# A change to a kernel

A Trainium2 kernel in raw Bass. Each change is traced through the code before it is run; then its result is given, and at the end why.

## The inputs

From the reference program:

~~~python
D_MODEL = 1024
BATCH = 1
SEQ = 512
DEPTH = 2
DEC_BATCH = 8
DEC_SEQ = 1
PAST_LEN = 512
PAGE_SIZE = 128
N_EVEN = (DEPTH + 1) // 2
N_ODD = DEPTH // 2
RMS_EPS = 1e-6
NEG = -1e30
HEAD_DIM = 64
A_HEADS = 8
A_WIDTH = A_HEADS * HEAD_DIM
A_BRANCHES = ((128, 1), (512, 4), (2048, 16))
A_MAX_WINDOW = 2048
A_KEYS = 128
A_BLOCK = 128
POOL_WINDOWS = (2, 4, 8, 16)
POOL_GROUPS = 4
POOL_WIDTH = D_MODEL - A_WIDTH
POOL_GROUP_DIM = POOL_WIDTH // POOL_GROUPS
POOL_HIST = max(POOL_WINDOWS) - 1
EVEN_IN = 3 * A_WIDTH + POOL_WIDTH
EVEN_MIX = A_WIDTH + POOL_WIDTH
GDN_HEADS = 8
GDN_DK = 128
GDN_DV = 128
GDN_QK = GDN_HEADS * GDN_DK
GDN_VW = GDN_HEADS * GDN_DV
GDN_CONV_CH = 2 * GDN_QK + GDN_VW
CONV_WIDTH = 4
GDN_CHUNK = 64
ODD_IN = GDN_CONV_CH + GDN_VW + 2 * GDN_HEADS
FFN_HIDDEN = -(-8 * D_MODEL // (3 * 256)) * 256
kernel_name = 'hybrid_dilated_pool_gdn_decoder_step'
F32 = jnp.float32
~~~

The reference program's inputs, by name, type and shape:

~~~text
x_prompt: float32 [1, 512, 1024]
x_sample: float32 [8, 1, 1024]
state_a_k: float32 [1, 8, 512, 8, 64]
state_a_v: float32 [1, 8, 512, 8, 64]
state_pool: float32 [1, 8, 15, 512]
state_conv: float32 [1, 8, 3, 3072]
state_gdn: float32 [1, 8, 8, 128, 128]
norm_mix: float32 [2, 1024]
norm_ffn: float32 [2, 1024]
w_in_a: float32 [1, 1024, 2048]
w_out_a: float32 [1, 1024, 1024]
w_pool: float32 [1, 4, 128, 128]
pool_scale: float32 [1, 512]
w_in_c: float32 [1, 1024, 4112]
w_conv_c: float32 [1, 4, 3072]
a_log_c: float32 [1, 8]
dt_bias_c: float32 [1, 8]
norm_out_c: float32 [1, 128]
w_out_c: float32 [1, 1024, 1024]
w_ffn_gate: float32 [2, 1024, 2816]
w_ffn_up: float32 [2, 1024, 2816]
w_ffn_down: float32 [2, 2816, 1024]
norm_final: float32 [1024]
~~~

## The kernel

This version passes the check below. Parts that the changes do not touch are left out, as marked.

~~~python
import math
from contextlib import ExitStack
import concourse.bass as bass
import numpy as np
from concourse import mybir
F32 = mybir.dt.float32
F32R = mybir.dt.float32r
ALU = mybir.AluOpType
ACT = mybir.ActivationFunctionType
AX = mybir.AxisListType
P = 128
D_MODEL = 1024
SEQ = 512
NS = 8
T = SEQ + NS
TH = T // 2
KD = D_MODEL // P
HEADS = 8
HD = 64
A_W = HEADS * HD
PAST = 512
POOL_HIST = 15
POOL_WINDOWS = (2, 4, 8, 16)
QB = SEQ // P
FFN = 2816
FT = FFN // P
PARTS = (8, 8, 6)
GH = 8
CONV = 4
# ... lines 30 to 37 left out
N_IN_A = 0
N_OUT_A = N_IN_A + 16
N_FFN0 = N_OUT_A + KD
N_FFN = 2 * FT + KD * len(PARTS)
N_IN_C = N_FFN0 + N_FFN
# ... lines 43 to 45 left out
BLOCK = KD * P
IN_A_TILES = [4 * r + t for r in (3, 2, 1, 0) for t in range(4)]
C_ID = 0
# ... lines 49 to 88 left out
def decode_table():
    dist = [PAST - t for t in range(PAST - KEYS_A, PAST)] + [PAST - 4 * r for r in range(KEYS_B)] + [0]
    rows = [[8.0 * (log_count(d) - slope(h) * d) for d in dist] for _ in range(NS) for h in range(HEADS)]
    return np.asarray(rows, np.float32)
def pool_table():
    rows = [[1.0 / min(t + 1, w) for t in range(SEQ)] + [1.0 / w] * NS for w in POOL_WINDOWS]
    return np.broadcast_to(np.asarray(rows, np.float32).reshape(1, -1), (P, len(rows) * T)).copy()
def select_table():
    return np.repeat(np.eye(NS, dtype=np.float32), P, 1)
# ... lines 98 to 107 left out
    def done(self, name, instruction):
        assert self.names[name] == self.n % len(self.names), (name, self.n)
        self.n += 1
        instruction.then_inc(self.sem, 1)
def build(nc, a, o):
    ctx = ExitStack()
    with ctx:
        def sem(name):
            return ctx.enter_context(nc.semaphore(name))
        def sb(name, cols, dt=F32, stack=ctx):
            shape = [P, *cols] if isinstance(cols, (list, tuple)) else [P, cols]
            return stack.enter_context(nc.sbuf_tensor(name, shape, dt))
# ... lines 120 to 123 left out
        wconv = sb("wconv", [CONV, 3 * GH])
# ... lines 125 to 128 left out
        w_hi = sb("w_hi", [2, BLOCK], F32R)
        w_lo = sb("w_lo", [2, BLOCK], F32R)
# ... lines 131 to 137 left out
        h_hi = sb("h_hi", [KD, T], F32R)
        h_lo = sb("h_lo", [KD, T], F32R)
# ... lines 140 to 143 left out
        with ExitStack() as s:
# ... lines 145 to 151 left out
            prod = sb("prod", [2, A_W], F32, s)
# ... lines 153 to 176 left out
        with ExitStack() as s:
            zc = sb("zc", [3, CONV - 1 + T], F32, s)
            y = sb("y", [3, T], F32, s)
            delta = sb("delta", G_END, F32, s)
            chist = sb("chist", [3 * GH, NS, CONV - 1], F32, s)
            cprod = sb("cprod", [3 * GH, NS], F32, s)
            rows = sb("rows", T, F32, s)
            acol = sb("acol", 4, F32, s)
            tokcols = sb("tokcols", [QB, 64], F32, s)
            z_rows = sb("z_rows", [3, P], F32, s)
            with ExitStack() as s1:
                wab_hi = sb("wab_hi", [KD, 64], F32R, s1)
                wab_lo = sb("wab_lo", [KD, 64], F32R, s1)
                crow = sb("crow", 3 * GH * P, F32, s1)
                ctmp = sb("ctmp", [3 * GH, NS], F32, s1)
                wab_raw = sb("wab_raw", [KD, 2 * GH], F32, s1)
                wab_pad = sb("wab_pad", [KD, 64], F32, s1)
                ab = sb("ab", T, F32, s1)
# ... lines 195 to 235 left out
        acc = ctx.enter_context(nc.psum_tensor("acc", [P, 4, 512], F32))
        aux = ctx.enter_context(nc.psum_tensor("aux", [P, 4, 512], F32))
# ... lines 238 to 254 left out
        ident = const[:, C_ID:C_ID + P]
# ... lines 256 to 263 left out
        w_hi_made, w_lo_made = sem("w_hi_made"), sem("w_lo_made")
        acc_full = sem("acc_full")
        acc_read = sem("acc_read")
        h_hi_made, h_lo_made, sq_made, ss_added = (sem(n) for n in ("h_hi_made", "h_lo_made", "sq_made", "ss_added"))
        ss_clear, ss_full, ln_made, rstd_made = (sem(n) for n in ("ss_clear", "ss_full", "ln_made", "rstd_made"))
        silu_made, gu_made, g_hi_made, g_lo_made = (sem(n) for n in ("silu_made", "gu_made", "g_hi_made", "g_lo_made"))
# ... lines 270 to 272 left out
        delta_in, crow_in, wab_in, acol_in, s_read, s_stored, st_stored, zr_stored = (
# ... lines 274 to 333 left out
        for g in range(4):
            pool_att += [f"run{g}{n}{x}" for n in range(g + 1) for x in "ab"] + [f"mean{g}", f"pool{g}"]
# ... lines 336 to 346 stand in the diff
            "pe": ["tail_q", "tail_k"],
            "act": ["tap_q", "tap_k", "silu_q", "silu_k", "silu_g"],
            "dve": ["z_q"] + taps("q") + ["z_k"] + taps("k"),
        }.items()}
        ga = {e: Steps(sem(f"heads_a_{e}"), n) for e, n in {
            "pe": ["gc", "beta", "ss_q", "tail_v", "ss_k", "kk", "t_turned", "p1", "t1", "p2", "u1", "t2", "p3", "u2", "t3",
# ... lines 353 to 360 left out
        gb = {e: Steps(sem(f"heads_b_{e}"), n) for e, n in {
# ... lines 362 to 375 left out
        def _(sp):
            def load(n, slot, src, kt=KD):
                if not isinstance(n, int) or n >= 2:
                    sp.wait_ge(w_lo_made, n - 1)
                sp.dma_start(w_raw[:, slot, 0:kt * P].rearrange("p (k m) -> p k m", m=P), src).then_inc(w_loaded[slot], 16)
            for b in range(QB):
                sp.dma_start(x_tok[:, b], a["x_prompt"][0, b * P:(b + 1) * P, :]).then_inc(x_in[b], 16)
# ... lines 383 to 388 left out
            sp.wait_ge(acc_full, N_OUT_A)
            sp.dma_start(o["pool_sample"][0, :, 0:POOL_HIST - 1, :], a["state_pool"][0, :, 1:POOL_HIST, :]).then_inc(copied, 16)
            sp.dma_start(o["conv_sample"][0, :, 0:CONV - 2, :], a["state_conv"][0, :, 1:CONV - 1, :]).then_inc(copied, 16)
            def cached(dst, src, b0, signal):
                cache = src[0, b0:b0 + 4].rearrange("b t h d -> t b (h d)")
                sp.dma_start(dst[:, :, 0, :], cache[PAST - KEYS_A:PAST]).then_inc(signal, 16)
                sp.dma_start(dst[0:KEYS_B, :, 1, :], cache[0:PAST - KEYS_A:4]).then_inc(signal, 16)
            def own_row(dst, r, b0, signal):
                for b in range(4):
                    sp.dma_start(dst[KEYS_B:KEYS_B + 1, b, 1, :], z_tok[b0 + b:b0 + b + 1, r, :]).then_inc(signal, 16)
            sp.wait_ge(at["dve"].sem, at["dve"].at("z_kept"))
# ... lines 400 to 403 left out
            sp.wait_ge(at["dve"].sem, at["dve"].at("sum_b3"))
            cached(ck, a["state_a_k"], 4, ck2_in)
            own_row(ck, 1, 4, self2_in)
            sp.wait_ge(at["dve"].sem, at["dve"].at(f"sum_b{NS - 1}"))
# ... lines 408 to 433 left out
            def turn(it, ahead=None, a_on=True, b_on=True):
# ... lines 435 to 452 left out
                if b_on:
                    sp.wait_ge(b_dve.sem, b_dve.at(f"s{QB - 1}", it - 2))
                    sp.dma_start(gdn_prompt, state[:]).then_inc(st_stored, 16)
                if ahead:
                    load(N_IN_C + 4 * it + 5, 1, ahead[1])
                if b_on:
                    sp.wait_ge(b_dve.sem, b_dve.at("s_new", it - 2))
                    sp.dma_start(gdn_sample, s_in[:]).then_inc(s_stored, 16)
# ... lines 461 to 474 left out
            for b in range(QB + 1):
                sp.wait_ge(fin["dve"].sem, fin["dve"].at(f"y_tok{b}"))
                if b < QB:
                    sp.dma_start(o["y_prompt"][0, b * P:(b + 1) * P, :], y_tok[:, b]).then_inc(y_stored, 16)
                else:
                    sp.dma_start(o["y_sample"].rearrange("b t d -> (b t) d"), y_tok[0:NS, b]).then_inc(y_stored, 16)
            sp.wait_ge(y_stored, 16 * (QB + 1))
            sp.wait_ge(stored, 16 * 5)
            for q in range(2):
                sp.wait_ge(k_stored[q], 32)
            sp.wait_ge(copied, 16 * (2 * NS + 2))
            sp.wait_ge(s_stored, 16 * GH)
            sp.wait_ge(st_stored, 16 * GH)
            sp.wait_ge(zr_stored, 32 * GH)
        @block.tensor
        def _(pe):
            def product(n, slot, kt, xh, xl, hi_at=None, lo_at=None):
                if not isinstance(n, int) or n >= 2:
                    pe.wait_ge(acc_read, n - 1)
                pe.wait_ge(w_hi_made, n + 1)
                for part, (w, x, ready) in enumerate(((w_hi, xh, hi_at), (w_hi, xl, lo_at), (w_lo, xh, None))):
                    if part == 2:
                        pe.wait_ge(w_lo_made, n + 1)
                    for k in range(kt):
                        if ready:
                            pe.wait_ge(*ready(k))
                        for b in range(2):
                            last = nc.tensor.matmul(acc[:, 2 * slot + b, 0:TH], w[:, slot, k * P:(k + 1) * P],
                                                    x[:, k, b * TH:(b + 1) * TH], start=part == 0 and k == 0,
                                                    stop=part == 2 and k == kt - 1)
                last.then_inc(acc_full, 1)
            def norm_sum(k):
                pe.wait_ge(ss_added, KD * (k + 1))
                for b in range(2):
                    mm = nc.tensor.matmul(aux[:, b, 0:TH], ones, ssum[:, b * TH:(b + 1) * TH], start=True, stop=True)
                mm.then_inc(ss_full, 1)
# ... lines 511 to 520 stand in the diff
                        product(base + 2 * i, 0, kt, g_hi, g_lo, lambda j: (g_hi_made, g_base + j + 1), lambda j: (g_lo_made, g_base + j + 1))
                        product(base + 2 * i + 1, 1, kt, g_hi, g_lo)
                    base += KD
                    g_base += kt
# ... lines 525 to 530 left out
            for m in range(KD):
                tr = nc.tensor.transpose(aux[:, 2, m * NS:(m + 1) * NS], xs_tok[0:NS, m * P:(m + 1) * P], ident[0:NS, 0:NS])
            U.done("xs", tr)
            for m in range(KD):
                if m >= 2:
                    pe.wait_ge(up["dve"].sem, up["dve"].at(f"x{m - 2}"))
                for b in range(QB):
                    if m == 0:
                        pe.wait_ge(x_in[b], 16)
# ... lines 540 to 546 stand in the diff
                pe.wait_ge(dve_at.sem, dve_at.at(("u_kept", "histT", "v_kept0", "v_kept1")[t]))
                for b in range(QB):
                    tr = nc.tensor.transpose(aux[:, 2 + t % 2, b * P:(b + 1) * P], zT[:, 8 + t, b * P:(b + 1) * P], ident)
                A.done(f"v_turned{t}", tr)
            def turn_k(t):
                pe.wait_ge(acc_read, 9 + t)
# ... lines 553 to 556 left out
                for b in range(QB):
                    tr = nc.tensor.transpose(aux[:, 2 + t % 2, b * P:(b + 1) * P], zT[:, 4 + t, b * P:(b + 1) * P], ident)
                A.done(f"k_turned{t}", tr)
            def pool_product(g):
                pe.wait_ge(at["pool"].sem, at["pool"].at(f"pool{g}"))
                pe.wait_ge(dve_at.sem, dve_at.at(f"tail_p{g}"))
                if g == 0:
                    pe.wait_ge(pool_in, 32)
                    pe.wait_ge(rstd_made, 1)
                else:
                    pe.wait_ge(dve_at.sem, dve_at.at(f"pool_lo{g - 1}"))
                for b in range(2):
                    mm = nc.tensor.matmul(auxv(0)[:, b], wpool[:, g], pooled[:, g % 2, b * TH:(b + 1) * TH], start=True, stop=True)
# ... lines 570 to 575 stand in the diff
                    for t in range(4):
                        tr = nc.tensor.transpose(aux[0:POOL_HIST + NS, 2, t * P:(t + 1) * P], zT[:, 12 + t, SEQ - POOL_HIST:T], ident)
                    A.done("u_turned", tr)
                    pe.wait_ge(hist_in, 16)
                    for g in range(4):
                        tr = nc.tensor.transpose(aux[:, 3, g * 120:(g + 1) * 120], hist_rows[0:120, g * P:(g + 1) * P], ident[0:120, 0:120])
# ... lines 582 to 588 left out
            pe.wait_ge(acc_read, 16)
            for r in range(3):
                for t in range(4):
                    tr = nc.tensor.transpose(acc[0:NS, r, t * P:(t + 1) * P], zT[:, 4 * r + t, SEQ:T], ident)
# ... lines 593 to 603 left out
            def turn_probs(h, b):
# ... lines 605 to 613 left out
                for k in range(b + 1):
                    tr = nc.tensor.transpose(aux[:, 2, k * P:(k + 1) * P], prob[:, h % 2, off + k * P:off + (k + 1) * P], ident)
# ... lines 616 to 658 left out
            for h in range(HEADS + 1):
# ... lines 660 to 667 left out
                if h:
                    weigh(h - 1, QB - 1)
                    if h % 2 == 0:
                        t = h // 2 - 1
                        pe.wait_ge(dve_at.sem, dve_at.at(f"o{h - 1}"))
                        for b in range(QB):
                            tr = nc.tensor.transpose(aux[:, 2, b * P:(b + 1) * P], o_tok[:, b], ident)
                        A.done(f"o_turned{t}", tr)
            pe.wait_ge(act_at.sem, act_at.all())
            pe.wait_ge(dve_at.sem, dve_at.all())
            for n in range(KD):
# ... lines 679 to 692 stand in the diff
                pe.wait_ge(h_lo_made, KD * 3)
                for k in range(KD):
                    for b in range(2):
# ... lines 696 to 720 stand in the diff
                ha, hb = it - 1, it - 2
                def wait(steps, name, h):
                    pe.wait_ge(steps.sem, steps.at(name, h))
                def weights_product(j):
                    if g_on and (a_on or j >= 12):
                        if j == 6 and a_on:
                            wait(ga["dve"], "z_v", ha)
                        if j in (12, 18):
                            wait(gg["dve"], "z_q" if j == 12 else "z_k", it)
                        product_sixth(N_IN_C + 4 * it + j // 6, j // 6 % 2, j % 6)
                def tail_rows(stage, h, name, n, zslot, slot):
                    pe.wait_ge(acc_read, n + 1)
# ... lines 733 to 741 left out
                def turned(name, bank, src):
                    for c in range(QB):
                        tr = nc.tensor.transpose(aux[:, bank, c * P:(c + 1) * P], src(c), ident)
# ... lines 745 to 770 left out
                def chunk_k(c):
                    if b_on:
                        wait(gb["dve"], f"s{c - 1}", hb)
                        B.done(f"ks{c}", nc.tensor.matmul(aux[:, 2, 0:P], kbg[:, c * P:(c + 1) * P], state[:], start=True, stop=True))
                def chunk_v(c):
                    if b_on:
                        if c:
                            wait(gb["dve"], f"r{c}", hb)
# ... lines 779 to 881 left out
                if a_on:
                    if b_on:
                        wait(gb["dve"], "s_new", hb)
# ... lines 885 to 902 left out
            for e in ("dve", "act"):
                pe.wait_ge(gb[e].sem, gb[e].all(GH))
# ... lines 905 to 910 left out
            for b in range(QB + 1):
                rows_b = P if b < QB else NS
                pe.wait_ge(fd.sem, fd.at(f"y{KD - 1}") if b < 2 else fd.at(f"y_tok{b - 2}"))
                for m in range(KD):
                    tr = nc.tensor.transpose(acc[0:rows_b, m // 4 + 2 * (b % 2), (m % 4) * P:(m % 4 + 1) * P], y_fin[:, m, b * P:b * P + rows_b], ident)
                Z.done(f"y{b}", tr)
        @block.scalar
        def _(act):
            def convert(n, slot, turn):
                act.wait_ge(w_loaded[slot], 16 * turn + 16)
                if not isinstance(n, int) or n >= 2:
                    act.wait_ge(acc_full, n - 1)
                nc.scalar.activation(w_hi[:, slot], w_raw[:, slot], ACT.Copy).then_inc(w_hi_made, 1)
            def gamma(k, m):
                return column(par, KD * NORM_ROWS[k] + m)
            def norm_tile(k, m, slot, x_sem, x_at):
# ... lines 927 to 930 left out
                if k < 4:
                    nc.scalar.activation(h_hi[:, m], xT[:, m], ACT.Copy, scale=gamma(k, m)).then_inc(h_hi_made, 1)
                nc.scalar.activation(sq[:, slot], xT[:, m], ACT.Square).then_inc(sq_made, 1)
            def norm_factor(k):
                nc.scalar.preload_act_table_set("natural_log_exp_and_others")
                act.wait_ge(ss_full, k + 1)
                nc.scalar.activation(halves(rstd), auxv(0), ACT.Ln, bias=eps_col, scale=1.0 / D_MODEL).then_inc(ln_made, 1)
# ... lines 938 to 955 stand in the diff
                        for s in range(2):
                            n = base + 2 * i + s
                            if not last:
                                convert(n + 1, 1 - s, base // 2 + i + s)
                            if part == 2:
                                norm_tile(k + 1, 2 * i + s, s, acc_read, n + 1)
# ... lines 962 to 975 left out
            nc.scalar.preload_act_table_set("natural_log_exp_and_others")
            convert(0, 0, 0)
# ... lines 978 to 987 stand in the diff
                        act.wait_ge(pe_at.sem, pe_at.at(f"pooled{x}"))
                        A.done(name, nc.scalar.activation(halves(g_hi[:, 4 + x]), auxv(0), ACT.Copy, scale=par[:, 40 + x:41 + x]))
# ... lines 990 to 1020 left out
            for n in range(KD):
                convert(N_OUT_A + n + 1, (n + 1) % 2, (N_OUT_A + n + 1) // 2)
# ... lines 1023 to 1033 stand in the diff
            R.done("exp_sp", nc.scalar.activation(abt[32:40, 1], abt[32:40, 1], ACT.Exp))
            act.wait_ge(R.sem, R.at("exp_sp"))
            R.done("ln_sp", nc.scalar.activation(abt[32:40, 1], abt[32:40, 1], ACT.Ln, bias=one_col[32:40]))
            R.done("exp_a", nc.scalar.activation(acol[32:40, 2:3], acol[32:40, 0:1], ACT.Exp))
            G, A, B = gg["act"], ga["act"], gb["act"]
            def turn(it, g_on, a_on, b_on):
# ... lines 1040 to 1050 left out
                def v_new(c):
                    if b_on:
                        wait(gb["pe"], f"v{c}", hb)
                        if c:
                            wait(gb["pe"], f"s{c - 1}", hb)
                        B.done(f"v{c}", nc.scalar.activation(vnew[:], aux[:, 2, P:2 * P], ACT.Copy))
                def last_tap(stage, name, r, h, zslot, n):
                    act.wait_ge(acc_read, n + 1)
# ... lines 1059 to 1061 left out
                def silu(stage, name, h, out):
                    wait(ga["dve"] if name == "v" else gg["dve"], f"tap_{name}3", h)
# ... lines 1064 to 1076 left out
                if a_on:
                    wait(gg["act"], "silu_k", ha)
# ... lines 1079 to 1111 left out
                if b_on:
                    wait(B, "oT", hb)
                    wait(gb["dve"], "do", hb)
                    B.done("o_sq", nc.scalar.activation(osq, yo[:], ACT.Square))
                to_t(3)
                if b_on:
                    wait(gb["pe"], "osum", hb)
                    B.done("o_ln", nc.scalar.activation(halves(ors), auxv(1), ACT.Ln, bias=eps_col, scale=1.0 / P))
                    wait(B, "o_ln", hb)
# ... lines 1121 to 1129 left out
                if a_on:
                    wait(ga["dve"], "kbg", ha)
                    if b_on:
                        wait(gb["pe"], "dx", hb)
# ... lines 1134 to 1137 left out
                if b_on:
                    wait(gb["dve"], "og", hb)
                    apart(act)
                    B.done("g_hi", nc.scalar.activation(g_hi[:, hb], yo[:], ACT.Copy))
                if g_on:
                    act.wait_ge(acc_read, n0 + 3)
# ... lines 1144 to 1159 left out
        def _(dve):
            def convert(n, slot):
                dve.wait_ge(w_hi_made, n + 1)
                nc.vector.tensor_tensor(w_lo[:, slot], w_raw[:, slot], w_hi[:, slot].bitcast(F32), ALU.subtract).then_inc(w_lo_made, 1)
            def norm_tile(k, m, x_sem=None, x_at=None):
# ... lines 1165 to 1167 left out
                nc.vector.scalar_tensor_tensor(h_lo[:, m], xT[:, m], column(par, KD * NORM_ROWS[k] + m), h_hi[:, m].bitcast(F32),
                                               ALU.mult, ALU.subtract).then_inc(h_lo_made, 1)
            def add_to_stream(n, m, slot):
                dve.wait_ge(acc_full, n + 1)
                nc.vector.tensor_tensor(halves(xT[:, m]), accv(slot), halves(xT[:, m]), ALU.add).then_inc(acc_read, 1)
            def scaled(out, n, slot):
# ... lines 1174 to 1184 stand in the diff
                        dve.wait_ge(silu_made, g + 1)
                        dve.wait_ge(acc_read, n + 2)
# ... lines 1187 to 1192 stand in the diff
                        for s in range(2):
                            convert(base + 2 * i + s + 1, 1 - s)
                            add_to_stream(base + 2 * i + s, 2 * i + s, s)
                            if part == 2:
# ... lines 1197 to 1208 left out
            U.done("wconv", nc.vector.tensor_copy(wconv[:].rearrange("p i t -> p (i t)"), aux[:, 3, 64:160]))
# ... lines 1210 to 1213 left out
                U.done(f"x{m}", nc.vector.tensor_copy(xT[:, m, 0:SEQ], aux[:, m % 2]))
            dve.wait_ge(U.sem, U.all())
# ... lines 1216 to 1221 stand in the diff
                w = POOL_WINDOWS[g]
                A.done(f"tail{g}", nc.vector.tensor_reduce(tail[:], histT[:, g, :, POOL_HIST - (w - 1):POOL_HIST], AX.X, ALU.add))
                dve.wait_ge(A.sem, A.at(f"tail{g}"))
                A.done(f"tail_sum{g}", nc.vector.tensor_tensor(tail[:], tail[:], zT[:, 12 + g, SEQ:T], ALU.add))
                dve.wait_ge(A.sem, A.at(f"tail_sum{g}"))
                if g >= 2:
                    dve.wait_ge(pe_at.sem, pe_at.at(f"pooled{g - 2}"))
# ... lines 1229 to 1235 stand in the diff
                    A.done("u_kept", nc.vector.tensor_copy(u_tok[0:23], aux[0:23, 2]))
                    dve.wait_ge(pe_at.sem, pe_at.at("hist_turned"))
# ... lines 1238 to 1252 left out
            def samples(h, b):
                if (h, b) in spread_at:
# ... lines 1255 to 1263 left out
                    for x in range(2):
                        if n:
                            dve.wait_ge(A.sem, A.at(f"sum_{'ab'[x]}{n - 1}"))
                        A.done(f"prod_{'ab'[x]}{n}", nc.vector.tensor_tensor(prod[0:ext[x], x], acc[0:ext[x], n % 2], ck[0:ext[x], n % 4, x], ALU.mult))
                    for x in range(2):
                        dve.wait_ge(A.sem, A.at(f"prod_{'ab'[x]}{n}"))
                        A.done(f"sum_{'ab'[x]}{n}", nc.vector.tensor_reduce(
                            dec_s[0:ext[x], x, n * HEADS:(n + 1) * HEADS], prod[0:ext[x], x].rearrange("p (h d) -> p h d", d=HD), AX.X, ALU.add))
# ... lines 1272 to 1333 left out
            for n in range(KD):
                convert(N_OUT_A + n + 1, (n + 1) % 2)
                add_to_stream(N_OUT_A + n, n, n % 2)
                norm_tile(1, n)
            ffn(1, N_FFN0, 0)
# ... lines 1339 to 1360 stand in the diff
            R.done("beta1", nc.vector.tensor_scalar(abt[0:8, 0], abt[0:8, 0], 1.0, None, ALU.add))
            own(R, "beta1")
            own(ppool, "rows_zero")
            R.done("beta", nc.vector.reciprocal(rows[0:8], abt[0:8, 0]))
            dve.wait_ge(acol_in, 32)
            R.done("dt", nc.vector.tensor_scalar(abt[32:40, 0], ab[32:40], acol[32:40, 1:2], None, ALU.add))
            own(R, "dt")
            R.done("abs", nc.vector.scalar_tensor_tensor(abt[32:40, 1], abt[32:40, 0], -1.0, abt[32:40, 0], ALU.mult, ALU.min))
            own(pact, "ln_sp")
            R.done("sp", nc.vector.scalar_tensor_tensor(abt[32:40, 2], abt[32:40, 0], 0.0, abt[32:40, 1], ALU.max, ALU.add))
            own(pact, "exp_a")
            R.done("nega", nc.vector.tensor_scalar(acol[32:40, 3:4], acol[32:40, 2:3], -1.0, None, ALU.mult))
            own(R, "nega")
# ... lines 1374 to 1381 stand in the diff
                ha, hb = it - 1, it - 2
                n0 = N_IN_C + 4 * it
                def wait(steps, name, h):
                    dve.wait_ge(steps.sem, steps.at(name, h))
                def chunk_col(row):
                    return tokcols[:, :, bass.ds(row + ha, 1)].to_broadcast([P, QB, P])
                def chunks(x):
                    return x[:, 0:SEQ].rearrange("p (c m) -> p c m", m=P)
                def conv(stage, name, r, h, zslot, taps=range(CONV - 1)):
                    if taps[0] == 0:
                        wait(ga["act"] if name == "v" else gg["act"], f"tap_{name}", h)
# ... lines 1393 to 1398 left out
                def rows_out(stage, name, r, h, slot):
                    wait(ga["pe"] if name == "v" else gg["pe"], f"tail_{name}", h)
# ... lines 1401 to 1419 left out
                def new_state(c):
                    if not b_on:
                        return
                    wait(gb["pe"], f"s{c}", hb)
                    if c == 0:
                        B.done("s0", nc.vector.tensor_copy(state[:], aux[:, 2, 2 * P:3 * P]))
                    else:
                        wait(B, f"s{c - 1}", hb)
                        B.done(f"s{c}", nc.vector.scalar_tensor_tensor(state[:], state[:], sm[:, 6, c:c + 1], aux[:, 2, 2 * P:3 * P], ALU.mult, ALU.add))
                def residue(c):
                    if b_on:
                        wait(gb["pe"], f"ks{c}", hb)
# ... lines 1432 to 1440 left out
                if a_on:
                    wait(ga["pe"], "beta", ha)
# ... lines 1443 to 1493 left out
                if b_on:
# ... lines 1495 to 1497 left out
                    wait(B, "dv", hb)
                    B.done("dqk", nc.vector.tensor_tensor(sm[:, 3], sm[:, 2], aux[:, 2, 2 * NS:3 * NS], ALU.mult))
                    wait(B, "dqk", hb)
# ... lines 1501 to 1508 left out
                if b_on:
                    wait(gb["pe"], "dv_turned", hb)
# ... lines 1511 to 1514 left out
                if b_on:
                    wait(B, "d_rows", hb)
# ... lines 1517 to 1524 left out
                if b_on:
                    wait(gb["pe"], "outer", hb)
                    wait(gb["pool"], "s_decayed", hb)
                    B.done("s_new", nc.vector.tensor_tensor(s_in[:].rearrange("p b m -> p (b m)"), s_in[:].rearrange("p b m -> p (b m)"),
                                                            aux[:, 2:4].rearrange("p a t -> p (a t)"), ALU.add))
                if b_on:
                    wait(gb["act"], "o_rs", hb)
                    B.done("on", nc.vector.scalar_tensor_tensor(yo[:], yo[:], par[:, 44:45], ors, ALU.mult, ALU.mult))
                    wait(B, "on", hb)
# ... lines 1534 to 1555 left out
                if g_on:
                    convert(n0 + 4, 0)
                if b_on:
# ... lines 1559 to 1564 stand in the diff
            with dve.Fori(2, GH) as it:
                turn(it, True, True, True)
            turn(GH, False, True, True)
            turn(GH + 1, False, False, True)
            with dve.Fori(0, KD // 2) as i:
# ... lines 1570 to 1575 left out
            dve.wait_ge(rstd_made, 5)
            dve.wait_ge(acc_read, N_ALL)
# ... lines 1578 to 1584 left out
        def _(pool):
            def add_squares(k):
                if k:
                    pool.wait_ge(ss_full, k)
                nc.gpsimd.memset(ssum[:], 0.0).then_inc(ss_clear, 1)
                pool.wait_ge(ss_clear, k + 1)
                def add(i):
                    for s in range(2):
                        before = KD * k + 2 * i + s
                        pool.wait_ge(sq_made, before + 1)
                        if k or s or not isinstance(i, int):
                            pool.wait_ge(ss_added, before)
                        nc.gpsimd.tensor_tensor(ssum[:], ssum[:], sq[:, s], ALU.add).then_inc(ss_added, 1)
                add(0)
                with pool.Fori(1, KD // 2) as i:
                    add(i)
# ... lines 1601 to 1611 left out
            for g in range(4):
                pool.wait_ge(acc_read, g + 1)
                src = zT[:, 12 + g]
                for n in range(g + 1):
                    dst, s = run[:, n % 2], 1 << n
# ... lines 1617 to 1640 left out
            pool.wait_ge(acc_full, N_OUT_A + 1)
            for q in range(2):
                pool.wait_ge(k_stored[q], 32)
            pool.wait_ge(stored, 16 * 5)
            pool.dma_start(delta[:], a["delta_table"]).then_inc(delta_in, 16)
            pool.dma_start(crow[0:3 * NS], a["state_conv"][0].rearrange("b i c -> (b i) c")).then_inc(crow_in, 16)
# ... lines 1647 to 1662 stand in the diff
            def turn(it, a_on, b_on):
                ha, hb = it - 1, it - 2
                def wait(steps, name, h):
# ... lines 1666 to 1670 left out
                if a_on:
                    if b_on:
                        wait(ga["pe"], "beta", hb)
# ... lines 1674 to 1687 left out
                if b_on:
                    pool.wait_ge(s_read, 16 * hb + 16)
                    wait(gb["pe"], "dx", hb)
# ... lines 1691 to 1727 left out
~~~

## The check

Each version is built for the chip and then run in the instruction-level simulator with its race detector on. The run must end, and the outputs must be finite and agree with the reference within bounds. A version can fail by a data race, a semaphore race, a deadlock, NaN or inf, wrong values, a read of memory that it has not written, or a refusal by the build. The simulator fills memory that was never written with NaN and refuses most reads of bytes that still belong to an earlier tile. The race detector takes semaphore waits and drains, with what follows from them, as order. Queue order serves between TensorE's matmuls and transposes, except in the row-tile case below; on another engine it does not order a compute instruction's write after an earlier compute instruction's read, whatever the distance. It also counts as data races, when nothing orders them, two engines on one PSUM bank and 32-partition quadrant, reads included; two matmuls from different row tiles of one tiling mode into one bank and quadrant; and two Pool instructions in which different Q7 cores both read or both write the same 16 partitions, the cores being counted from each operand's start partition. A wait on an engine's compute instruction covers its earlier compute instructions. Most reads of SBUF or PSUM bytes last written under another tensor's name are refused, padding included.

## Change 1, to the kernel above

~~~diff
--- before.py
+++ after.py
@@ -336,11 +336,11 @@
         at = {e: Steps(sem(f"mix_{e}"), n) for e, n in
               {"pe": pe_att, "dve": dve_att, "act": act_att, "pool": pool_att}.items()}
         pre = {e: Steps(sem(f"pre_{e}"), n) for e, n in {
-            "pe": ["chist0", "chist1", "ab", "rows_turned"],
+            "pe": ["ab", "chist0", "chist1", "rows_turned"],
             "act": ["wab_hi", "exp_b", "exp_sp", "ln_sp", "exp_a"],
-            "dve": ["wab_lo", "chist0", "chist1", "prod0", "prod1", "sum1", "prod2", "sum2", "ab",
-                    "beta1", "beta", "dt", "abs", "sp", "nega", "g", "cum", "tokcols"],
-            "pool": ["zc", "wab_zero", "wab_pad_b", "wab_pad_a", "rows_zero", "ip_ones"],
+            "dve": ["wab_lo", "ab", "beta1", "beta", "dt", "abs", "sp", "nega", "g", "cum",
+                    "chist0", "chist1", "prod0", "prod1", "sum1", "prod2", "sum2", "tokcols"],
+            "pool": ["wab_zero", "wab_pad_b", "wab_pad_a", "rows_zero", "zc", "ip_ones"],
         }.items()}
         taps = lambda r: [f"tap_{r}{i}" for i in range(4)]
         gg = {e: Steps(sem(f"heads_g_{e}"), n) for e, n in {
@@ -511,10 +511,12 @@
             def normed(k):
                 return {"hi_at": lambda kt: (h_hi_made, KD * k + kt + 1), "lo_at": lambda kt: (h_lo_made, KD * k + kt + 1)}
             def ffn(k, base, g_base):
+                product(base, 0, KD, h_hi, h_lo, **normed(k))
                 norm_sum(k)
-                for kt in PARTS:
-                    with pe.Fori(0, kt) as i:
-                        product(base + 2 * i, 0, KD, h_hi, h_lo, **normed(k))
+                product(base + 1, 1, KD, h_hi, h_lo)
+                for part, kt in enumerate(PARTS):
+                    with pe.Fori(0 if part else 1, kt) as i:
+                        product(base + 2 * i, 0, KD, h_hi, h_lo)
                         product(base + 2 * i + 1, 1, KD, h_hi, h_lo)
                     base += 2 * kt
                     with pe.Fori(0, KD // 2) as i:
@@ -540,7 +542,6 @@
                     tr = nc.tensor.transpose(aux[:, m % 2, b * P:(b + 1) * P], x_tok[:, b, m * P:(m + 1) * P], ident)
                 U.done(f"x{m}", tr)
             pe.wait_ge(up["dve"].sem, up["dve"].at(f"x{KD - 1}"))
-            norm_sum(0)
             A, dve_at, act_at = at["pe"], at["dve"], at["act"]
             def turn_v(t):
                 pe.wait_ge(acc_read, 5 + t)
@@ -570,6 +571,8 @@
                 A.done(f"pooled{g}", mm)
             for n in range(16):
                 product(N_IN_A + n, n % 2, KD, h_hi, h_lo, **(normed(0) if n == 0 else {}))
+                if n == 0:
+                    norm_sum(0)
                 if n == 4:
                     pe.wait_ge(acc_read, 4)
                     pe.wait_ge(up["dve"].sem, up["dve"].all())
@@ -679,14 +682,25 @@
                 product(N_OUT_A + n, n % 2, KD, g_hi, g_lo)
             ffn(1, N_FFN0, 0)
             R = pre["pe"]
+            G, A, B = gg["pe"], ga["pe"], gb["pe"]
+            def product_sixth(n, slot, j):
+                if j == 0:
+                    pe.wait_ge(acc_read, n - 1)
+                    pe.wait_ge(w_hi_made, n + 1)
+                if j == 4:
+                    pe.wait_ge(w_lo_made, n + 1)
+                w, x = ((w_hi, h_hi), (w_hi, h_lo), (w_lo, h_hi))[j // 2]
+                for k in range(4 * (j % 2), 4 * (j % 2) + 4):
+                    if isinstance(n, int) and n == N_IN_C and j < 4:
+                        pe.wait_ge(*normed(2)["hi_at" if j < 2 else "lo_at"](k))
+                    for b in range(2):
+                        last = nc.tensor.matmul(acc[:, 2 * slot + b, 0:TH], w[:, slot, k * P:(k + 1) * P],
+                                                x[:, k, b * TH:(b + 1) * TH], start=j == 0 and k == 0, stop=j == 5 and k == KD - 1)
+                if j == 5:
+                    last.then_inc(acc_full, 1)
+            for j in range(6):
+                product_sixth(N_IN_C, 0, j)
             norm_sum(2)
-            pe.wait_ge(rstd_made, 3)
-            pe.wait_ge(crow_in, 16)
-            for half in range(2):
-                for t in range(12):
-                    tile = 12 * half + t
-                    tr = nc.tensor.transpose(aux[:, half, t * 24:(t + 1) * 24], crow[0:24, tile * P:(tile + 1) * P], ident[0:24, 0:24])
-                R.done(f"chist{half}", tr)
             pe.wait_ge(pre["dve"].sem, pre["dve"].at("wab_lo"))
             for w, x, part in ((wab_hi, h_hi, 0), (wab_hi, h_lo, 1), (wab_lo, h_hi, 2)):
                 pe.wait_ge(h_hi_made, KD * 3)
@@ -696,25 +710,18 @@
                         mm = nc.tensor.matmul(aux[0:64, 2 + b, 0:TH], w[:, k], x[:, k, b * TH:(b + 1) * TH],
                                               start=part == 0 and k == 0, stop=part == 2 and k == KD - 1)
             R.done("ab", mm)
-            G, A, B = gg["pe"], ga["pe"], gb["pe"]
-            def product_sixth(n, slot, j):
-                if j == 0:
-                    pe.wait_ge(acc_read, n - 1)
-                    pe.wait_ge(w_hi_made, n + 1)
-                if j == 4:
-                    pe.wait_ge(w_lo_made, n + 1)
-                w, x = ((w_hi, h_hi), (w_hi, h_lo), (w_lo, h_hi))[j // 2]
-                for k in range(4 * (j % 2), 4 * (j % 2) + 4):
-                    for b in range(2):
-                        last = nc.tensor.matmul(acc[:, 2 * slot + b, 0:TH], w[:, slot, k * P:(k + 1) * P],
-                                                x[:, k, b * TH:(b + 1) * TH], start=j == 0 and k == 0, stop=j == 5 and k == KD - 1)
-                if j == 5:
-                    last.then_inc(acc_full, 1)
-            for j in range(12):
-                product_sixth(N_IN_C + j // 6, j // 6, j % 6)
+            pe.wait_ge(rstd_made, 3)
+            pe.wait_ge(crow_in, 16)
+            for half in range(2):
+                for t in range(12):
+                    tile = 12 * half + t
+                    tr = nc.tensor.transpose(aux[:, half, t * 24:(t + 1) * 24], crow[0:24, tile * P:(tile + 1) * P], ident[0:24, 0:24])
+                R.done(f"chist{half}", tr)
+            for j in range(6):
+                product_sixth(N_IN_C + 1, 1, j)
             pe.wait_ge(pre["dve"].sem, pre["dve"].at("cum"))
             for c in range(QB):
-                tr = nc.tensor.transpose(aux[:, 0, c * 64:(c + 1) * 64], rows[0:64, c * P:(c + 1) * P], ident[0:64, 0:64])
+                tr = nc.tensor.transpose(aux[:, 2, c * 64:(c + 1) * 64], rows[0:64, c * P:(c + 1) * P], ident[0:64, 0:64])
             R.done("rows_turned", tr)
             pe.wait_ge(pre["dve"].sem, pre["dve"].at("tokcols"))
             def turn(it, g_on, a_on, b_on):
@@ -938,18 +945,24 @@
                 act.wait_ge(ln_made, k + 1)
                 nc.scalar.activation(rstd[:], rstd[:], ACT.Exp, scale=-0.5).then_inc(rstd_made, 1)
             def ffn(k, base, g_base):
+                convert(base + 1, 1, base // 2)
                 norm_factor(k)
                 nc.scalar.preload_act_table_set("silu_and_others")
                 for part, kt in enumerate(PARTS):
-                    with act.Fori(0, kt) as i:
+                    def gate_up(i, converted=False):
                         n = base + 2 * i
-                        convert(n + 1, 1, base // 2 + i)
+                        if not converted:
+                            convert(n + 1, 1, base // 2 + i)
                         act.wait_ge(acc_read, n + 1)
                         nc.scalar.activation(gate_s[:], gate_n[:], ACT.Silu).then_inc(silu_made, 1)
                         convert(n + 2, 0, base // 2 + i + 1)
                         act.wait_ge(gu_made, g_base + i + 1)
                         apart(act)
                         nc.scalar.activation(g_hi[:, i], gu[:], ACT.Copy).then_inc(g_hi_made, 1)
+                    if part == 0:
+                        gate_up(0, True)
+                    with act.Fori(0 if part else 1, kt) as i:
+                        gate_up(i)
                     base += 2 * kt
                     g_base += kt
                     def down(i, last):
@@ -978,10 +991,12 @@
             act.wait_ge(up["dve"].sem, up["dve"].at("par"))
             for m in range(KD):
                 norm_tile(0, m, m % 2, up["dve"].sem, up["dve"].at(f"x{m}"))
+            convert(N_IN_A + 1, 1, 0)
             norm_factor(0)
             A, pe_at, dve_at = at["act"], at["pe"], at["dve"]
             for n in range(16):
-                convert(N_IN_A + n + 1, (n + 1) % 2, (n + 1) // 2)
+                if n:
+                    convert(N_IN_A + n + 1, (n + 1) % 2, (n + 1) // 2)
                 for name in in_a_act.get(n - 1, []):
                     x = int(name[-1])
                     if name.startswith("pool_hi"):
@@ -1023,11 +1038,11 @@
                 norm_tile(1, n, n % 2, acc_read, N_OUT_A + n + 1)
             ffn(1, N_FFN0, 0)
             R = pre["act"]
-            norm_factor(2)
             pre_dve = pre["dve"]
             act.wait_ge(pre["pool"].sem, pre["pool"].at("wab_pad_a"))
             R.done("wab_hi", nc.scalar.activation(wab_hi[:], wab_pad[:], ACT.Copy))
             convert(N_IN_C + 1, 1, N_IN_C // 2)
+            norm_factor(2)
             act.wait_ge(pre_dve.sem, pre_dve.at("ab"))
             R.done("exp_b", nc.scalar.activation(abt[0:8, 0], ab[0:8], ACT.Exp, scale=-1.0))
             act.wait_ge(pre_dve.sem, pre_dve.at("abs"))
@@ -1174,11 +1189,13 @@
                 dve.wait_ge(acc_full, n + 1)
                 nc.vector.tensor_tensor(halves(out), accv(slot), halves(rstd), ALU.mult).then_inc(acc_read, 1)
             def ffn(k, base, g_base):
+                convert(base + 1, 1)
                 dve.wait_ge(rstd_made, k + 1)
                 for part, kt in enumerate(PARTS):
-                    with dve.Fori(0, kt) as i:
+                    def gate_up(i, converted=False):
                         n, g = base + 2 * i, g_base + i
-                        convert(n + 1, 1)
+                        if not converted:
+                            convert(n + 1, 1)
                         scaled(gate_n, n, 0)
                         convert(n + 2, 0)
                         scaled(up_n, n + 1, 1)
@@ -1187,6 +1204,10 @@
                         nc.vector.tensor_tensor(gu[:], up_n[:], gate_s[:], ALU.mult).then_inc(gu_made, 1)
                         dve.wait_ge(g_hi_made, g + 1)
                         nc.vector.tensor_tensor(g_lo[:, i], gu[:], g_hi[:, i].bitcast(F32), ALU.subtract).then_inc(g_lo_made, 1)
+                    if part == 0:
+                        gate_up(0, True)
+                    with dve.Fori(0 if part else 1, kt) as i:
+                        gate_up(i)
                     base += 2 * kt
                     g_base += kt
                     with dve.Fori(0, KD // 2 - 1) as i:
@@ -1216,6 +1237,7 @@
             convert(0, 0)
             for m in range(KD):
                 norm_tile(0, m)
+            convert(N_IN_A + 1, 1)
             dve.wait_ge(rstd_made, 1)
             A, pe_at, act_at, pool_at = at["dve"], at["pe"], at["act"], at["pool"]
             def tail_means(g):
@@ -1229,7 +1251,8 @@
                 A.done(f"tail_p{g}", nc.vector.scalar_tensor_tensor(pooled[:, g % 2, SEQ:T], tail[:], 1.0 / w, zT[:, 12 + g, SEQ:T], ALU.mult, ALU.subtract))
                 dve.wait_ge(A.sem, A.at(f"tail_p{g}"))
             for n in range(16):
-                convert(N_IN_A + n + 1, (n + 1) % 2)
+                if n:
+                    convert(N_IN_A + n + 1, (n + 1) % 2)
                 scaled(zT[:, IN_A_TILES[n]], N_IN_A + n, n % 2)
                 if n == 4:
                     dve.wait_ge(pe_at.sem, pe_at.at("u_turned"))
@@ -1339,22 +1362,10 @@
             R, ppe, pact, ppool = pre["dve"], pre["pe"], pre["act"], pre["pool"]
             def own(steps, name, turn=0):
                 dve.wait_ge(steps.sem, steps.at(name, turn))
-            dve.wait_ge(rstd_made, 3)
             own(pact, "wab_hi")
             R.done("wab_lo", nc.vector.tensor_tensor(wab_lo[:], wab_pad[:], wab_hi[:].bitcast(F32), ALU.subtract))
-            for half in range(2):
-                own(ppe, f"chist{half}")
-                R.done(f"chist{half}", nc.vector.tensor_copy(chist[:, 12 * half:12 * half + 12].rearrange("p t b i -> p (t b i)"), aux[:, half, 0:288]))
-            own(R, "chist1")
             convert(N_IN_C + 1, 1)
-            for i in range(CONV - 1):
-                dst = cprod if i == 0 else ctmp
-                if i == 2:
-                    own(R, "sum1")
-                R.done(f"prod{i}", nc.vector.tensor_tensor(dst[:], chist[:, :, :, i], wconv[:, i].unsqueeze(2).to_broadcast([P, 3 * GH, NS]), ALU.mult))
-                if i:
-                    own(R, f"prod{i}")
-                    R.done(f"sum{i}", nc.vector.tensor_tensor(cprod[:], cprod[:], ctmp[:], ALU.add))
+            dve.wait_ge(rstd_made, 3)
             own(ppe, "ab")
             R.done("ab", nc.vector.tensor_tensor(halves(ab[0:64]), aux[0:64, 2:4, 0:TH], halves(rstd[0:64]), ALU.mult))
             own(pact, "exp_b")
@@ -1374,8 +1385,20 @@
             R.done("g", nc.vector.tensor_scalar(abt[32:40, 0], abt[32:40, 2], acol[32:40, 3:4], None, ALU.mult))
             own(R, "g")
             R.done("cum", nc.vector.tensor_tensor_scan(rows[32:40], delta[32:40, G_KEEP:G_KEEP + T], abt[32:40, 0], 0.0, ALU.mult, ALU.add))
+            for half in range(2):
+                own(ppe, f"chist{half}")
+                R.done(f"chist{half}", nc.vector.tensor_copy(chist[:, 12 * half:12 * half + 12].rearrange("p t b i -> p (t b i)"), aux[:, half, 0:288]))
+            own(R, "chist1")
+            for i in range(CONV - 1):
+                dst = cprod if i == 0 else ctmp
+                if i == 2:
+                    own(R, "sum1")
+                R.done(f"prod{i}", nc.vector.tensor_tensor(dst[:], chist[:, :, :, i], wconv[:, i].unsqueeze(2).to_broadcast([P, 3 * GH, NS]), ALU.mult))
+                if i:
+                    own(R, f"prod{i}")
+                    R.done(f"sum{i}", nc.vector.tensor_tensor(cprod[:], cprod[:], ctmp[:], ALU.add))
             own(ppe, "rows_turned")
-            R.done("tokcols", nc.vector.tensor_copy(tokcols[:].rearrange("p c m -> p (c m)"), aux[:, 0, 0:256]))
+            R.done("tokcols", nc.vector.tensor_copy(tokcols[:].rearrange("p c m -> p (c m)"), aux[:, 2, 0:256]))
             G, A, B = gg["dve"], ga["dve"], gb["dve"]
             identity = ident.unsqueeze(1).to_broadcast([P, QB, P])
             def turn(it, g_on, a_on, b_on):
@@ -1559,6 +1582,7 @@
                     wait(gb["act"], "g_hi", hb)
                     B.done("g_lo", nc.vector.tensor_tensor(g_lo[:, hb], yo[:], g_hi[:, hb].bitcast(F32), ALU.subtract))
                     dve.wait_ge(st_stored, 16 * (it - 1))
+            own(ppool, "zc")
             turn(0, True, False, False)
             own(ppool, "ip_ones")
             turn(1, True, True, False)
@@ -1647,16 +1671,16 @@
             pool.dma_start(wab_raw[:], w_in_c[:, 4 * QK:].rearrange("(k p) m -> p k m", p=P)).then_inc(wab_in, 16)
             pool.dma_start(acol[32:40, 0:1], a["a_log_c"].rearrange("o h -> h o")).then_inc(acol_in, 16)
             pool.dma_start(acol[32:40, 1:2], a["dt_bias_c"].rearrange("o h -> h o")).then_inc(acol_in, 16)
-            add_squares(2)
-            pool.wait_ge(acc_read, N_IN_C)
-            pool.wait_ge(g_lo_made, FT)
-            R.done("zc", nc.gpsimd.memset(zc[:, :, 0:CONV - 1], 0.0))
             R.done("wab_zero", nc.gpsimd.memset(wab_pad[:], 0.0))
             pool.wait_ge(wab_in, 16)
             pool.wait_ge(R.sem, R.at("wab_zero"))
             R.done("wab_pad_b", nc.gpsimd.tensor_copy(wab_pad[:, :, 0:GH], wab_raw[:, :, 0:GH]))
             R.done("wab_pad_a", nc.gpsimd.tensor_copy(wab_pad[:, :, 32:32 + GH], wab_raw[:, :, GH:2 * GH]))
             R.done("rows_zero", nc.gpsimd.memset(rows[:], 0.0))
+            add_squares(2)
+            pool.wait_ge(acc_read, N_IN_C)
+            pool.wait_ge(g_lo_made, FT)
+            R.done("zc", nc.gpsimd.memset(zc[:, :, 0:CONV - 1], 0.0))
             pool.wait_ge(pre["dve"].sem, pre["dve"].all())
             R.done("ip_ones", nc.gpsimd.tensor_copy(ip[:].rearrange("p n c m -> p (n c) m"), ident.unsqueeze(1).to_broadcast([P, (NL - 1) * QB, P])))
             A, B = ga["pool"], gb["pool"]
~~~

### Trace

1. The hunks in order:
- `pre` name lists: PE, DVE and Pool steps are reordered.
- PE `ffn`: product `base` goes before `norm_sum(k)`, then product `base+1`; the part-0 loop starts at 1.
- PE: `norm_sum(0)` moves behind product 0.
- PE section before the heads: `product_sixth` is defined earlier with per-tile waits. The order becomes product N_IN_C, `norm_sum(2)`, `ab`, chist transposes, product N_IN_C+1, `rows_turned` into aux bank 2.
- ACT `ffn`, the start of ACT and the ACT pre-section: a convert goes ahead of `norm_factor`; trip 0 is peeled.
- DVE likewise; chist/prod/sum move behind `cum`; `tokcols` reads bank 2; `own(ppool, "zc")` is added.
- Pool: wab and rows steps go before `add_squares(2)`; `zc` goes after its waits.

2. Do names match issue order, given the assert in `done`? PE issues ab, chist0, chist1, rows_turned. DVE issues wab_lo, ab, beta1, beta, dt, abs, sp, nega, g, cum, chist0, chist1, prod0, prod1, sum1, prod2, sum2, tokcols. Pool issues wab_zero, wab_pad_b, wab_pad_a, rows_zero, zc, ip_ones. ACT issues wab_hi, exp_b, exp_sp, ln_sp, exp_a. Every list agrees, so the assert holds.

3. Constants: N_OUT_A=16, N_FFN0=24, N_FFN=44+24=68, N_IN_C=92. For ffn(1, 24), PE product 24 waits acc_read 23, w_hi_made 25 and w_lo_made 25, plus h_hi_made 9..16 and h_lo_made 9..16. Tile 24 is converted by the `N_OUT_A + n + 1` loop at n=7. Nothing needed there depends on rstd.

4. Can ACT `convert(25, 1, 12)` block `norm_factor`? It waits acc_full 24, given by product 23, and w_loaded[1] at 16*12+16. SP's `load` waits w_lo_made 24 for n=25, met before product 24. PE then runs `norm_sum(1)` once ss_added is 16, and ACT proceeds. DVE's convert(25) waits w_hi_made 26, which ACT gives before rstd is needed. No cycle.

5. Peeled trip i=0: ACT skips convert 25, waits acc_read 25, does Silu, then convert 26 after acc_full 25. DVE does scaled 24, convert 26, scaled 25. Trip i=1 converts 27 and 28; PE trip 1 issues 26 and 27. Middle trip i=4: products 32, 33 and converts 33, 34. Last trip i=7: products 38, 39 and converts 39, 40. Then base=40. Each number occurs once, and parts 1 and 2 start at 0 with nothing skipped. Semaphore counts match the old stream.

6. Is dropping `normed(k)` from later products safe? Product `base` waits for all eight h_hi and h_lo tiles on the same PE queue, and later matmuls are behind those sequencer waits. h tiles are rewritten by norm k+1 only in part 2's down products, after the gate and up products have completed. Closed.

7. w_hi overwrite by convert(n): acc_full n-1 means product n-2 is complete, and that product waited w_lo_made n-1. So both PE's and DVE's reads of that slot are finished. Placing this convert earlier leaves its own guard intact.

8. Start: ACT convert(1, 1, 0) has n below 2, so no acc_full wait, and turn 0 equals the old (0+1)//2. DVE convert(1) follows. The loops skip n=0. PE writes banks 0-1 in `norm_sum(0)` after waiting DVE x7, the last reader. The n=4 work uses banks 2-3, while `pool_product` on banks 0-1 waits rstd_made 1 for g=0. No collision with the Ln read.

9. N_IN_C: `product_sixth(92, 0, j)` at j=0 waits acc_read 91 and w_hi_made 93. Slot 0 was last read by add 90, counted by acc_read 91. j=0,1 wait h_hi_made 17..24, j=2,3 wait h_lo_made 17..24, and j=4 waits w_lo_made 93. j=5 increments acc_full to 93. Tile 92 is converted inside ffn, since the old pre-section also began with convert 93.

10. Pre-section deadlock? ACT: wab_hi (Pool wab_pad_a), convert 93 (acc_full 92), norm_factor(2) (ss_full 3). PE: product 92, norm_sum(2) (ss_added 24), wab_lo, ab, rstd_made 3, chist, product 93, cum. DVE: wab_lo, convert 93, rstd_made 3, ab, ..., cum, chist. Product 93 needs w_lo_made 94, issued before the rstd wait. Pool's wab steps wait only wab_in and wab_zero, so `add_squares(2)` follows. No cycle.

11. PSUM banks: ACT's Ln reads banks 0-1 while PE's ab writes banks 2-3. chist transposes write 0-1 only after rstd_made 3, behind the Ln. DVE's ab reads 2-3 while chist writes 0-1. `rows_turned` writes bank 2 after DVE cum, whose count covers ab. DVE's chist reads touch 0-1 then. tokcols reads bank 2 after rows_turned, and PE waits tokcols before the heads, which also covers the chist reads.

12. Moved Pool writes: wab_pad and rows are now written during ffn(1). Do earlier tiles' users remain? Pool has waited acc_full 17, and PE issued product 16 after `act_at.all()` and `dve_at.all()`; k_stored and stored are waited too. Whether FFN scratch shares rows or wab_pad bytes stands in left-out lines; zc alone retains the g_lo_made wait.

13. zc: rows_zero no longer covers it, but DVE now waits `zc` before turn 0, so its z writes and taps are ordered. ACT's `last_tap` waits acc_read, given by DVE in that turn. `ip_ones` waits all DVE pre steps, which cover PE's chist read of crow and the ab read of wab_hi.

14. Who orders the delta load before cum? No printed line waits delta_in in either version. The removed predecessor on DVE is the chist chain through crow_in; acol_in, a later Pool-queue load, is still waited before dt. The Trainium skill's DMA page says completion is not ordered by queue. This stays a residual risk.

15. Activation tables: wab_hi and convert 93 now run under the silu set. Copy is a filler function; the Trainium skill's ScalarE page says such cheap functions sit in every set. `norm_factor` preloads its own set before Ln.

16. Values are unchanged: same matmuls, same start/stop flags. The riskiest new accesses are rows_zero and wab_pad early, closed by the acc_full 17 wait for attention tiles, and rows_turned in bank 2, closed by `cum`. No fault appears in the printed lines; the forecast is a pass, with doubt on hidden aliases and the delta load.

Verdict before the run: it passes the check (chance of passing: 80 in 100).

### Result

The version passed the check.

## Why change 1 passed

A near version failed with a data race:

~~~text
RaceCondition: Single-core race (core 0)
READ(zc) without proper synchronization with prior op WRITE(zc) which is Pool instruction #85, but this READ is only synchronized with Pool instructions through #84.
Prior Instruction I-9425 :  PL Memset wait:S[g_lo_made]>=22 out=[dt.float32@zc_set:[[1569, 128], [523, 3], [1, 3]]] mode=Const constant=0  update:S[pre_pool]++1
[cut]
~~~

From that version to this one:

~~~diff
--- before.py
+++ after.py
@@ -1583,4 +1583,5 @@
                     B.done("g_lo", nc.vector.tensor_tensor(g_lo[:, hb], yo[:], g_hi[:, hb].bitcast(F32), ALU.subtract))
                     dve.wait_ge(st_stored, 16 * (it - 1))
+            own(ppool, "zc")
             turn(0, True, False, False)
             own(ppool, "ip_ones")
~~~

The riskiest edit is the Pool reorder. Before it, `zc` was zeroed ahead of `rows_zero` on the same Pool semaphore, so DVE's `own(ppool, "rows_zero")` before `beta` also covered the memset of `zc[:, :, 0:CONV - 1]`. After it, `zc` follows `rows_zero` and `add_squares(2)`. The `rows_zero` wait, and the chain through `ss_added`, `ss_full` and `rstd_made`, all end before it. DVE's next Pool wait, `ip_ones`, comes only after turn 0.

The added `own(ppool, "zc")` before `turn(0, True, False, False)` restores the order. It is the only line in which the near version differs. That version's message names READ(zc) against the Pool memset #85, ordered only through #84. By issue order #84 is likely the last add of `add_squares(2)`, directly before the memset. The reader is likely a turn-0 tap; the message cuts its name.

The deciding rule is the check's: a wait on an engine's compute instruction covers its earlier compute instructions, never its later ones. The early `wab_pad` and `rows` writes no longer wait for `acc_read` at `N_IN_C` or `g_lo_made` at `FT`; whether their bytes are shared with anything still live is not printed. Two PSUM moves have their guards in the printed code: `norm_factor(2)` reads aux banks 0-1 before `rstd_made` 3 lets the `chist` transposes in, and `rows_turned` uses bank 2 only after `cum`. No printed line waits `delta_in` before `cum`.

On a chip. No chip run of this version is shown, and a pass in the simulator leaves that open.

The trace in hindsight. The forecast was right. Step 13 decided it: it states that "rows_zero no longer covers it" and closes the point with the new DVE wait on `zc` before turn 0, exactly the near version's missing line. Step 12 rested on left-out lines: which buffers share the bytes of `rows` and `wab_pad`; step 14 saw no wait on `delta_in` in the printed lines. The pass shows that the simulator found no race or stale read in either place in this run; the lines that carry step 12 remain unseen. Step 16 ranked the early `rows_zero` and bank 2 as riskiest, while the near run shows the `zc` wait to be the fragile place.

To carry over. When steps that share one semaphore are reordered, list every write that a consumer's wait covered only because it came earlier, and check that each write now behind that wait is covered by another wait or an explicit drain before its first reader.
